# A change to a kernel

A Trainium2 kernel in raw Bass. Each change is traced through the code before it is run; then its result is given, and at the end why.

## The inputs

From the reference program:

~~~python
D_MODEL = 1024
BATCH = 1
SEQ = 256
DEPTH = 2
N_MEM = 256
D_FF = 2816
EPS = 1e-6
GLA_HEADS = 4
GLA_DK = D_MODEL // 2 // GLA_HEADS
GLA_DV = D_MODEL // GLA_HEADS
GLA_GATE_RANK = 16
GLA_GATE_TAU = 16.0
GLA_CHUNK = 64
MLA_HEADS = 8
MLA_Q_RANK = 384
MLA_KV_RANK = 256
MLA_NOPE = 128
MLA_ROPE = 64
MLA_DV = 128
ROPE_BASE = 10000.0
Q_BLOCK = 128
MEM_HEADS = 4
MEM_DH = 128
MEM_Q_WIDTH = MEM_HEADS * MEM_DH
MIX_WIDTH = D_MODEL + MEM_Q_WIDTH
GLA_WIDTHS = (GLA_HEADS * GLA_DK, GLA_HEADS * GLA_DK, GLA_HEADS * GLA_DV,
              GLA_GATE_RANK, GLA_HEADS * GLA_DV, MEM_Q_WIDTH)
GLA_IN = sum(GLA_WIDTHS)
GLA_SPLITS = tuple(int(c) for c in np.cumsum(GLA_WIDTHS)[:-1])
MLA_WIDTHS = (MLA_Q_RANK, MLA_KV_RANK, MLA_ROPE, MEM_Q_WIDTH)
MLA_IN = sum(MLA_WIDTHS)
MLA_SPLITS = tuple(int(c) for c in np.cumsum(MLA_WIDTHS)[:-1])
N_GLA = (DEPTH + 1) // 2
N_MLA = DEPTH // 2
DEPTH_2 = 1
D_MIX = D_MODEL
D_LRU = D_MIX // 2
LRU_HEADS = 8
CONV_WIDTH = 4
LRU_C = 8.0
def setup_inputs(seed=0):
    out = dict(first_inputs(seed))
    for name, value in second_inputs(seed + 1).items():
        if name != "x":
            out[name + "_2"] = value
    return out
def setup_inputs(seed=0):
    import zlib
    import numpy as np
    out = dict(_drawn_inputs(seed))
    spreads = {}
    factors = {'ffn1_norm': 3.083,
     'ffn2_norm': 3.936,
     'mem_norm': 7.709,
     'memq_norm': 8.0,
     'memk_norm': 8.0,
     'gla_out_norm': 4.093,
     'mla_q_norm': 8.0,
     'mla_kv_norm': 8.0,
     'mla_qn_norm': 8.0,
     'mla_qr_norm': 8.0,
     'mla_kn_norm': 8.0,
     'mla_kr_norm': 8.0,
     'norm1_g_2': 4.01,
     'conv_b_2': 3.542,
     'lru_ba_f_2': 29.041,
     'lru_bx_f_2': 27.014,
     'lru_ba_b_2': 33.028,
     'lru_bx_b_2': 21.443,
     'norm2_g_2': 4.974,
     'normf_g_2': 22.856}
    for name, (base, spread) in spreads.items():
        noise = np.random.default_rng([zlib.crc32(name.encode()), seed]).standard_normal(out[name].shape)
        drawn = base * np.exp(spread * noise) if base else spread * noise
        out[name] = __import__('jax').numpy.asarray(drawn.astype(out[name].dtype))
    for name, factor in factors.items():
        out[name] = (out[name] * factor).astype(out[name].dtype)
    return out
~~~

## The kernel

This version passes the check below. Parts that the changes do not touch are left out, as marked.

~~~python
from contextlib import ExitStack
import concourse.bass as bass
from concourse import mybir
import numpy as np
ALU = mybir.AluOpType
ACT = mybir.ActivationFunctionType
AX = mybir.AxisListType
F32 = mybir.dt.float32
F32R = mybir.dt.float32r
BF16 = mybir.dt.bfloat16
I32 = mybir.dt.int32
P = 128
D = 1024
KD = D // P
T = 256
TT = T // P
FF = 2816
EPS = 1e-6
HALF = 512
CW = 256
NCH = FF // CW
N_EVEN, N_ODD = (NCH + 1) // 2, NCH // 2
NFFN = 4
GH, GDK, GDV, GRANK, GC = 4, 128, 256, 16, 64
TAU = 16.0
MH, NOPE, ROPE, MDV = 8, 128, 64, 128
QR, KVR = 384, 256
EH, EDH = 4, 128
MEMW = EH * EDH
CAT = (D + MEMW) // P
DL = 512
CT = DL // P
CONV = 4
LRU_C = 8.0
# ... lines 35 to 41 stand in the diff
MIX_SLOTS = 4
NEG = -1.0e30
VROW = {}
def _pack(names):
    at = 0
    for name, n in names:
        VROW[name] = at
        at += n
    return at
NVA = _pack([("ffn1", 16), ("ffn2", 16), ("mix", 16), ("mem", 16), ("norm1", 8), ("norm2", 8), ("gla_b", 4),
             ("memq", 2), ("memk", 2), ("mlaq", 3), ("mlakv", 2), ("qn", 1), ("kn", 1), ("kr", 1), ("qr", 1),
             ("conv_w", 16), ("conv_b", 4)])
NVB = _pack([("ba_f", 4), ("ba_b", 4), ("bx_f", 4), ("bx_b", 4), ("lam_f", 4), ("lam_b", 4)])
C_ID, C_ONES, C_BLK, C_ROT, C_CAUSAL, C_GMASK, C_IOTA, C_PIDX, C_EPS, C_MEAN = 0, 128, 256, 384, 512, 640, 768, 800, 801, 802
NCONST = 930
NFOUR = 256 + 2 * T + 2 * T
def constants():
    c = np.zeros((P, NCONST), np.float32)
    i = np.arange(P)
    c[:, C_ID:C_ID + P] = np.eye(P)
    c[:, C_ONES:C_ONES + P] = 1.0
    c[:, C_BLK:C_BLK + P] = (i[:, None] // ROPE) == (i[None, :] // ROPE)
    rot = np.zeros((P, P), np.float32)
    h = ROPE // 2
    for m in range(P):
        if m % ROPE < h:
            rot[m + h, m] = -1.0
        else:
            rot[m - h, m] = 1.0
    c[:, C_ROT:C_ROT + P] = rot
    c[:, C_CAUSAL:C_CAUSAL + P] = np.where(i[None, :] <= i[:, None], 0.0, NEG)
    c[:, C_GMASK:C_GMASK + P] = (i[:, None] // GC == i[None, :] // GC) & (i[:, None] <= i[None, :])
    c[:, C_IOTA:C_IOTA + CAP] = 1.0 + np.arange(CAP)
    c[:, C_PIDX] = 1.0 + i % CAP
# ... lines 76 to 92 left out
def program(nc, A, out):
    ctx = ExitStack()
    with ctx:
        def sem(name):
            return ctx.enter_context(nc.semaphore(name))
# ... lines 98 to 112 left out
        xT = words(KD * T).rearrange("p (k t) -> p k t", k=KD)
        xn = words(TT * D).rearrange("p (t d) -> p t d", t=TT)
# ... lines 115 to 121 left out
        ident, ones = cst[:, C_ID:C_ID + P], cst[:, C_ONES:C_ONES + P]
# ... lines 123 to 125 left out
        iota, pidx, epsc = cst[:, C_IOTA:C_IOTA + CAP], cst[:, C_PIDX:C_PIDX + 1], cst[:, C_EPS:C_EPS + 1]
# ... lines 127 to 131 left out
        sq = xn.rearrange("p t d -> p (t d)")
# ... lines 133 to 151 left out
        ps = ctx.enter_context(nc.psum_tensor("ps", [P, 8, HALF], F32))
        def bank(b):
            return ps[:, b, :]
# ... lines 155 to 163 left out
        def wide(b):
            w = (1, 2, 8, 7, None, 4, 6, 3, 0, 5)[b]
            if w is None:
# ... lines 167 to 234 left out
        g_ln = sem("g_ln")
        g_diff = sem("g_diff")
        g_exp = sem("g_exp")
        g_feat = sem("g_feat")
        sT_zero = sem("sT_zero")
        r_silu = sem("r_silu")
        rg_done = sem("rg_done")
        go_ssq = sem("go_ssq")
        og_done = sem("og_done")
        sq_done = sem("sq_done")
        rs_done = sem("rs_done")
        nrm_done = sem("nrm_done")
        mx_done = sem("mx_done")
        pn_done = sem("pn_done")
        rope_done = sem("rope_done")
        lw_zero = sem("lw_zero")
        lw_loaded = sem("lw_loaded")
        upad = sem("upad")
        conv_done = sem("conv_done")
        l_exp = sem("l_exp")
        l_m2 = sem("l_m2")
        l_root = sem("l_root")
        l_ic = sem("l_ic")
        late_loaded = [sem("late_loaded0"), sem("late_loaded1")]
        four_low = sem("four_low")
        lru_full = sem("lru_full")
        lru_high = sem("lru_high")
        lru_out = sem("lru_out")
        tri_ready = sem("tri_ready")
        r_work = sem("r_work")
        r_max = sem("r_max")
        r_exp = sem("r_exp")
# ... lines 267 to 272 stand in the diff
        sge_ready = sem("sge_ready")
        es_done = sem("es_done")
        eh_done = sem("eh_done")
        tr_done = sem("tr_done")
        hT_ready = sem("hT_ready")
        peT_ready = sem("peT_ready")
        eo_act = sem("eo_act")
        eo_dve = sem("eo_dve")
        cmb_done = sem("cmb_done")
        dn_half = sem("dn_half")
        bias_done = sem("bias_done")
        out_done = sem("out_done")
        order, where = [], {}
        count = {"act": 0, "dve": 0}
        def plan(name, bnk, eng):
            count[eng] += 1
            where[name] = (len(order), bnk, eng, count[eng])
            order.append(name)
        def done(name):
            return where[name][0] + 1
        def out_of(name):
            _, _, eng, n = where[name]
            return (act_out if eng == "act" else dve_out), n
        def tbank(name):
            return bank(where[name][1])
        alt = ["act", "dve"]
        def plan_mem(L):
            for h in range(EH):
                plan(f"mk{L}.{h}", h, alt[h % 2])
                if h == 2:
                    plan(f"R{(1, 4)[L]}", 4, "dve")
            for s in range(2):
# ... lines 305 to 375 left out
                g += 1
            if s == 1:
                for t in range(TT):
                    plan(f"mlv{s}{t}", g % 8, alt[g % 2])
                    g += 1
            plan(f"rq{s}", g % 8, "dve")
            g += 1
        plan_heads("e1", EH)
        plan_heads("m", MH)
        g = 0
        for nm in [f"lx{i}" for i in range(CT)]:
            plan(nm, g % 8, "dve")
            g += 1
        plan("R6", 7, "act")
        for nm in [f"lg{i}" for i in range(CT)] + ["fo0"]:
            plan(nm, g % 8, "dve")
            g += 1
        for dr in range(2):
            for w in "ri":
                for i in range(CT):
                    plan(f"l{w}{dr}{i}", g % 8, "act")
                    g += 1
        for i in range(1, CT):
            plan(f"fo{i}", g % 8, "dve")
            g += 1
        for i in range(CT):
            for t in range(TT):
                plan(f"fa{i}{t}", g % 8, "dve")
                g += 1
        for i in range(CT):
            plan(f"fb{i}", i, "act")
# ... lines 407 to 414 stand in the diff
        plan("cum", 3, "dve")
        prev, seen = {}, {}
        for name in order:
            b = where[name][1]
            prev[name] = seen.get(b)
            seen[b] = name
        WOUT = ((4, 5, 0, 1, 2, 3), (4, 5, 0, 1, 2, 3))
        WOUT2 = (2, 3, 0, 1)
        mix_slots = []
        for L in range(2):
            mix_slots += [(f"memkv{L}", i) for i in range(4)]
            if L == 0:
                mix_slots += [("gla", c) for c in (0, 256, 512, 768, 1024, 1280, 1536, 1792, 2064, 2320, 2576, 2832,
                                                   3088, 3344)]
            else:
                mix_slots += [("mla", (0, 256)), ("mla", (256, 256)), ("mla", (512, 192)), ("mla", (704, 256)),
                              ("mla", (960, 256))]
                mix_slots += [("uq", i) for i in range(4)] + [("ukv", i) for i in range(2)]
            mix_slots += [(f"wout{L}", i) for i in WOUT[L]]
        mix_slots += [("none", 2)] + [("win2", i) for i in range(4)] + [("wout2", i) for i in WOUT2]
        LATE = [("win2", 4), ("win2", 5)]
        slot_no = {k: n for n, k in enumerate(mix_slots)}
        def mix_slot_free(eng, n):
            what, i = mix_slots[n]
            if what == "none":
                return
            if what.startswith("wout"):
                i = (*WOUT, WOUT2)[int(what[-1])].index(i)
                eng.wait_ge(wout_used, (0, CAT // 2, CAT)[("wout0", "wout1", "wout2").index(what)] + i + 1)
                return
            L = what[-1]
# ... lines 446 to 531 left out
        r_rows = xn
# ... lines 533 to 554 left out
        xe = flat(memhat)[:, 3 * HALF:3 * HALF + KD * CAP].rearrange("p (k s) -> p k s", k=KD)
        eout = flat(xT)[:, 0:2 * HALF].rearrange("p (h n) -> p h n", h=2)
# ... lines 557 to 559 left out
        S1 = v3(E0 + 72, TT, CAP)
# ... lines 561 to 567 left out
        gain2 = flat(memT)[:, KD * NE + D:KD * NE + D + KD]
# ... lines 569 to 586 left out
        def _(sp):
# ... lines 588 to 672 left out
            sp.dma_start(ident, A["const"][:, C_ID:C_ID + P]).then_inc(ident_loaded, 16)
            for t in range(TT):
                sp.dma_start(xn[:, t, :], A["x"][0][t * P:(t + 1) * P, :]).then_inc(x_loaded[t], 16)
# ... lines 676 to 704 left out
            for n, (t, h) in enumerate((t, h) for t in range(TT) for h in range(2)):
                sp.wait_ge(out_done, n + 1)
                sp.dma_start(out[0][t * P:(t + 1) * P, h * HALF:(h + 1) * HALF],
                             xn[:, t, h * HALF:(h + 1) * HALF]).then_inc(stored, 16)
# ... lines 709 to 767 left out
        def _(pe):
            def begin(name):
                if prev[name] is not None:
                    pe.wait_ge(*out_of(prev[name]))
            def end(ins):
                ins.then_inc(tile_done, 1)
# ... lines 774 to 778 left out
            def zero_y():
                for b in range(4, 8):
                    pe.matmul(bank(b), zero_bf[0:1, 0:P], zero_bf[0:1, :], start=True, stop=False,
                              skip_group_check=True)
            def ffn(f):
# ... lines 784 to 789 left out
                def gate_up_first(b):
                    if f:
                        pe.wait_ge(gu_split, NCH * f * 2 + 2)
                    for k in range(KD if f else 0):
                        if k % 2 == 0:
                            fed(n, k // 2)
                        for j in range(2):
                            for i in range(2):
                                y = ps[:, 2 * b + j, i * T:(i + 1) * T]
                                for m, (w_, x_) in enumerate(terms(b, i, j, k)):
                                    ins = pe.matmul(y, w_, x_, start=(k == i == m == 0), stop=(k == KD - 1 and m == 2),
                                                    skip_group_check=True)
                    for m in range(0 if f else 3):
                        for i in range(2):
                            pe.wait_ge((gu_hi, gu_hi, gu_split)[m], i + 1)
                            for k in range(KD):
# ... lines 806 to 810 left out
                                for j in range(2):
                                    w_, x_ = terms(b, i, j, k)[m]
                                    ins = pe.matmul(ps[:, 2 * b + j, i * T:(i + 1) * T], w_, x_, start=(k == i == m == 0),
                                                    stop=(k == KD - 1 and m == 2), skip_group_check=True)
# ... lines 815 to 817 left out
                    mean_square(n, bank(4)).then_inc(rsum_done, 1)
# ... lines 819 to 830 left out
                def down(c, b, first=False, last=False):
# ... lines 832 to 834 left out
                    for d in range(KD):
                        for j in range(2):
                            wl, wh = [w[:, j, d * P:(d + 1) * P] for w in (w_l, w_h)]
                            h_h, h_l = hi(hid)[:, b, j, :], hi(hid_lo)[:, b, j, :]
                            for m, (w_, h_) in enumerate(((wh, h_h), (wh, h_l), (wl, h_h))):
                                ins = pe.matmul(yT(d), w_, h_, start=(first and d % 2 == j == m == 0),
                                                stop=(last and j == 1 and m == 2), skip_group_check=True)
# ... lines 842 to 848 left out
                down(0, p, first=True)
# ... lines 850 to 857 left out
            def mem_turn():
                pe.wait_ge(r_done, 1)
                pe.wait_ge(mem_n, 2)
                for b in range(4):
                    begin(f"mh{b}")
                    for kk in range(2):
                        for t in range(TT):
                            k = 2 * b + kk
                            ins = pe.transpose(tbank(f"mh{b}")[:, kk * T + t * P:kk * T + (t + 1) * P],
                                               mem_rows[:, t, k * P:(k + 1) * P], ident)
                    end(ins)
# ... lines 869 to 895 left out
            def mem_kv(L, n):
                pe.wait_ge(memT_done, L + 1)
                for h in range(EH):
                    w = weights((f"memkv{L}", h // 2))
                    begin(f"mk{L}.{h}")
                    end(turned_split(f"mk{L}.{h}", w, (h % 2) * P, MEM))
                    if h == 2:
                        end(mean_square(n, tbank(f"R{n}")))
                for s in range(2):
                    w = weights((f"memkv{L}", 2 + s))
                    for t in range(TT):
                        begin(f"mv{L}.{s}{t}")
                        end(rows_split(f"mv{L}.{s}{t}", w, MEM, t))
            def piece(name):
                _, sq, _, vals, m, _ = pieces[piece_no[name]]
                begin(name)
# ... lines 912 to 916 left out
                end(ins)
            def heads(kind, scores, values, between=None):
                tag, n, causal_, _, _, before = kind
                for i in range(n + 3):
                    if i < n:
                        begin(f"{tag}.sc{i}")
                        end(scores(i, tbank(f"{tag}.sc{i}")))
                    if i == 2 and between is not None:
                        between()
                    if 2 <= i < n + 2:
                        h = i - 2
                        begin(f"{tag}.tr{h}")
                        pe.wait_ge(pn_done, before + h + 1)
                        for mt in range(TT):
                            for t in range(TT):
                                if causal_ and mt > t:
                                    continue
                                ins = pe.transpose(tbank(f"{tag}.tr{h}")[:, mt * T + t * P:mt * T + (t + 1) * P],
                                                   pp[:, h % 4, t, mt * P:(mt + 1) * P], ident)
                        end(ins)
                    if i >= 3:
                        h = i - 3
                        begin(f"{tag}.pv{h}")
                        pe.wait_ge(*out_of(f"{tag}.tr{h}"))
                        for mt in range(TT):
                            q0 = P if causal_ and mt else 0
                            ins = pe.matmul(tbank(f"{tag}.pv{h}")[:, q0:T], values[:, mt, h * P:(h + 1) * P],
                                            pT[:, h % 2, mt * T + q0:(mt + 1) * T], start=(mt == 0), stop=(mt == 1),
                                            skip_group_check=True)
                        end(ins)
# ... lines 947 to 960 left out
            def project_split(L, first, last):
                for n in range(first, last):
# ... lines 963 to 965 left out
                    for d in range(KD):
                        for j in range(2):
# ... lines 968 to 970 left out
                            for m, (c_, w_) in enumerate(((c_h, wh), (c_l, wh), (c_h, wl))):
                                ins = pe.matmul(yT(d), w_, c_, start=(n == 0 and d % 2 == j == m == 0),
                                                stop=(n == CAT // 2 - 1 and j == 1 and m == 2), skip_group_check=True)
# ... lines 974 to 976 left out
            def project_out():
                for n, s in enumerate(WOUT2):
                    pe.wait_ge(*((four_low, 2 * n + 2) if n < 2 else (lru_out, n - 1)))
                    w = weights(("wout2", s), 2)
                    for d in range(KD):
                        for j in range(2):
# ... lines 983 to 985 left out
                            for m, (m_, w_) in enumerate(((m_h, wh), (m_l, wh), (m_h, wl))):
                                ins = pe.matmul(yT(d), w_, m_, start=(n == 0 and d % 2 == j == m == 0),
                                                stop=(n == 3 and j == 1 and m == 2), skip_group_check=True)
# ... lines 989 to 992 left out
            for t in range(TT):
                pe.wait_ge(x_loaded[t], 16)
                for k in range(KD):
                    ins = pe.transpose(yT(k)[:, t * P:(t + 1) * P], xn[:, t, k * P:(k + 1) * P], ident)
# ... lines 997 to 1001 left out
            for w, c0 in (("q", 0), ("k", 512)):
                for h in range(GH):
                    wt = weights(("gla", c0 + (h // 2) * CW))
                    begin(f"{w}{h}")
                    end(turned_split(f"{w}{h}", wt, (h % 2) * P, XNT))
            begin("al")
# ... lines 1008 to 1012 left out
            end(ins)
            pe.wait_ge(alpha_loaded, 16)
            pe.wait_ge(*out_of("al"))
            for h in range(GH):
                begin(f"la{h}")
                end(pe.matmul(tbank(f"la{h}")[:, 0:T], alpha_w[0:GRANK, h * GDK:(h + 1) * GDK], al_T[0:GRANK, :],
                              start=True, stop=True))
            for w, c0 in (("v", 1024), ("r", 2064)):
                for s in range(4):
                    wt = weights(("gla", c0 + s * CW))
                    for t in range(TT):
                        begin(f"{w}{s}{t}")
                        end(rows_split(f"{w}{s}{t}", wt, XNT, t))
            for h in range(EH):
                wt = weights(("gla", 3088 + (h // 2) * CW))
                begin(f"qm0.{h}")
                end(turned_split(f"qm0.{h}", wt, (h % 2) * P, XNT))
            pe.wait_ge(g_feat, 3)
            for t in range(TT):
                begin(f"kd{t}")
                for h in range(GH):
                    ins = pe.transpose(tbank(f"kd{t}")[:, h * P:(h + 1) * P], kdec[:, h, t * P:(t + 1) * P], ident)
                end(ins)
            for t in range(TT):
                begin(f"gs{t}")
# ... lines 1038 to 1040 left out
                end(ins)
# ... lines 1042 to 1046 left out
            for n in range(3):
                t, r0 = n // 2, GC * (n % 2)
                for hp in range(2):
                    begin(f"u{n}{hp}")
# ... lines 1051 to 1054 left out
                    end(ins)
            def gla_out():
                pe.wait_ge(g_feat, 4)
                for t in range(TT):
                    pe.wait_ge(*out_of(("u01", "u21")[t]))
                    for h in range(GH):
                        name = f"go{t}{h}"
                        begin(name)
                        ins = pe.matmul(tbank(name)[:, 0:GDV], s_T[:, t, h, :], v_rows[:, t, h * GDV:(h + 1) * GDV],
                                        start=True, stop=False, skip_group_check=True)
                        for half in range(2):
                            c = 2 * t + half
                            if c:
                                q0 = t * P + half * GC
                                ins = pe.matmul(tbank(name)[half * GC:(half + 1) * GC, 0:GDV], qi[:, h, q0:q0 + GC],
                                                state[:, c - 1, h, :], start=False, stop=True, skip_group_check=True)
                        end(ins)
# ... lines 1072 to 1076 left out
            for b in range(4):
                begin(f"gt{b}")
                for kk in range(2):
                    for t in range(TT):
                        k = 2 * b + kk
                        ins = pe.transpose(tbank(f"gt{b}")[:, kk * T + t * P:kk * T + (t + 1) * P],
                                           o_rows[:, t, k * P:(k + 1) * P], ident)
                end(ins)
# ... lines 1085 to 1094 left out
            for name, c, at in (("cq0", 0, 0), ("cq1", 0, P), ("cq2", 256, 0), ("ckv0", 256, P), ("ckv1", 512, 0),
                                ("kr", 512, P)):
                w = weights(("mla", (c, 192 if c == 512 else 256)))
                begin(name)
                end(turned_split(name, w, at, XNT))
            def mem_query(h):
                w = weights(("mla", (704 + (h // 2) * CW, 256)))
                begin(f"qm1.{h}")
                end(turned_split(f"qm1.{h}", w, (h % 2) * P, XNT))
            def up_q(pr):
                mslot_landed(pe, ("uq", pr))
                w = mslot(("uq", pr))[:, 0:3 * 384].rearrange("p (k n) -> p k n", k=3)
                for h in range(2):
                    begin(f"qn{2 * pr + h}")
                    end(turned_out(f"qn{2 * pr + h}", w, h * NOPE, cq, 3))
                begin(f"qr{pr}")
                end(turned_out(f"qr{pr}", w, 2 * NOPE, cq, 3))
            def up_k(s):
                mslot_landed(pe, ("ukv", s))
                w = mslot(("ukv", s)).rearrange("p (k n) -> p k n", k=2)
                for i in range(4):
                    begin(f"kn{4 * s + i}")
                    end(turned_out(f"kn{4 * s + i}", w, i * 2 * P, ckv, 2))
            def up_v(s):
                w = mslot(("ukv", s)).rearrange("p (k n) -> p k n", k=2)
                for t in range(TT):
                    begin(f"mlv{s}{t}")
# ... lines 1122 to 1125 left out
                    end(ins)
            def turn_q(p):
                begin(f"rq{p}")
                pe.wait_ge(nrm_done, piece_no[f"nh.{p}"] + 1)
                end(pe.matmul(tbank(f"rq{p}"), rotm, flat(qr_T[:, 2 * p:2 * p + 2, :]), start=True, stop=True))
# ... lines 1131 to 1143 left out
            begin("rkr")
            pe.wait_ge(nrm_done, piece_no["nkr"] + 1)
            end(pe.matmul(tbank("rkr")[:, 0:T], rotm, krt, start=True, stop=True))
# ... lines 1147 to 1172 left out
            for k in range(KD):
                if k % 2 == 0:
                    fed(6, k // 2)
                for i in range(CT):
# ... lines 1177 to 1181 left out
                    if k == KD - 1:
                        end(ins)
            end(mean_square(6, tbank("R6")))
            def gate_or_four(w, i):
                wt = weights(("win2", (2 if w == "lg" else 4) + i // 2))
                begin(f"{w}{i}")
                end(turned_split(f"{w}{i}", wt, (i % 2) * P, XNT))
# ... lines 1189 to 1192 left out
            for dr in range(2):
                for j, w in enumerate("ri"):
                    for i in range(CT):
                        begin(f"l{w}{dr}{i}")
                        pe.wait_ge(conv_done, i + 1)
                        end(pe.matmul(tbank(f"l{w}{dr}{i}")[:, 0:T], lw[:, 2 * dr + j, i, :], conv[:, i, :],
                                      start=True, stop=True))
            for i in range(1, CT):
                gate_or_four("fo", i)
            pe.wait_ge(four_loaded, 16)
            for i in range(CT):
                pe.wait_ge(*out_of(f"fo{i}"))
                for t in range(TT):
                    begin(f"fa{i}{t}")
                    end(pe.matmul(tbank(f"fa{i}{t}")[:, 0:2 * P], four[:, i, t * P:(t + 1) * P], fc[:, 0:2 * P],
                                  start=True, stop=True))
            for i in range(CT):
                begin(f"fb{i}")
                pe.wait_ge(*out_of(f"fa{i}1"))
                for cs in range(2):
                    for t in range(TT):
                        at = 2 * P + (2 * cs + t) * T
                        ins = pe.matmul(tbank(f"fb{i}")[:, 0:T], fab[:, i, t, cs * P:(cs + 1) * P], fc[:, at:at + T],
                                        start=(cs == 0 and t == 0), stop=(cs == 1 and t == 1))
                end(ins)
            project_out()
            pe.wait_ge(rwg_done, 1)
            def logits(b):
                pe.wait_ge(x_ready, 4 * 7 + b + 1)
                for k in (2 * b, 2 * b + 1):
                    for t in range(TT):
# ... lines 1224 to 1236 stand in the diff
            begin("R7")
            pe.wait_ge(sum_done, 8)
            for t in range(TT):
                for half in range(2):
                    ins = pe.matmul(tbank("R7")[:, t:t + 1], sq[:, half * T + t * P:half * T + (t + 1) * P], mean[:, 0:1],
# ... lines 1242 to 1260 stand in the diff
            for i, (t, m, of) in enumerate(((0, tri, 0), (1, ones, 0), (1, tri, 1))):
# ... lines 1262 to 1284 stand in the diff
                        pe.wait_ge(peT_ready, e)
                    w = landed_wide(i).rearrange("p (k n) -> p k n", k=2)
                    for kk in range(2):
                        k = 2 * (i % 4) + kk
                        for j in range(NJ):
                            ins = pe.matmul(ps[j * CAP:(j + 1) * CAP, half, :], xe[:, k, :],
                                            w[:, kk, j * HALF:(j + 1) * HALF], start=(k == 0), stop=(k == KD - 1))
                    ins.then_inc(moe_used, 1)
                pe.wait_ge(eh_done, e + 1)
                for b in range(4):
                    ins = pe.transpose(bank(0)[:, b * P:(b + 1) * P],
                                       ehid.rearrange("p (q b) -> p b q", b=4)[:, b, :], ident)
                ins.then_inc(tr_done, 1)
                pe.wait_ge(sge_ready, e + 1)
                for t in range(TT):
                    ins = pe.transpose(bank(1)[:, t * P:(t + 1) * P], sge[:, t, :], ident)
                ins.then_inc(tr_done, 1)
                gather(e + 1)
                pe.wait_ge(hT_ready, e + 1)
                if q is not None:
                    pe.wait_ge(eo_act, e)
                    pe.wait_ge(eo_dve, e)
                for i in range(8, 12):
                    j = i - 8
                    w = landed_wide(i).rearrange("p (c n) -> p c n", c=4)
                    for h in range(2):
                        for c in range(4):
                            ins = pe.matmul(ps[c * CAP:(c + 1) * CAP, 2 + h, :],
                                            ehT[:, c * P + j * CAP:c * P + (j + 1) * CAP],
                                            w[:, c, h * HALF:(h + 1) * HALF], start=(j == 0), stop=(j == NJ - 1))
                        if i == 11 and h == 0:
                            ins.then_inc(dn_half, 1)
                    ins.then_inc(moe_used, 1)
                pe.wait_ge(peT_ready, e + 1)
                for h in range(2):
                    pe.wait_ge((eo_act, eo_dve)[h], e + 1)
                    for t in range(TT):
# ... lines 1322 to 1328 stand in the diff
                    expert(3 * q + 1 + r, 12 + 12 * r, q)
        @block.scalar
        def _(act):
            chain = [0]
            def link(ins):
                chain[0] += 1
                ins.then_inc(act_chain, 1)
                act.wait_ge(act_chain, chain[0])
            def feed(n, late=True):
                gname, g0 = GAINS[n]
                for b in range(4):
                    act.wait_ge(x_ready, 4 * n + b + 1)
                    if late:
                        for k in (2 * b, 2 * b + 1):
                            ins = act.activation(hi(xnT)[:, k, :], xT[:, k, :], ACT.Copy, scale=vcol(gname, g0 + k))
                        ins.then_inc(xnT_act, 1)
                    squares(b)
            def squares(b):
                act.activation(sq[:, b * 2 * T:(b + 1) * 2 * T], flat(xT[:, 2 * b:2 * b + 2, :]),
                               ACT.Square).then_inc(nsq_done, 1)
            def root(of):
                act.activation(rrow, of, ACT.Sqrt, bias=epsc).then_inc(r_root, 1)
            def feed_normed(n):
                gname, g0 = GAINS[n]
                for b in range(4):
                    act.wait_ge(xs_done, 4 * (1, 4).index(n) + b + 1)
                    for k in (2 * b, 2 * b + 1):
                        ins = act.activation(hi(xnT)[:, k, :], xs[:, k, :], ACT.Copy, scale=vcol(gname, g0 + k))
                    ins.then_inc(xnT_act, 1)
            def split_gu(f, c, b):
                gu_landed(act, f, c, b)
# ... lines 1360 to 1366 left out
            def split_mix(key):
# ... lines 1368 to 1371 left out
                if hi_before[n] is not None:
                    mix_slot_free(act, hi_before[n])
                act.activation(hi(mix_hi_part(key)), mslot(key), ACT.Copy).then_inc(mix_hi, 1)
            def split_ahead(key):
                after_next = SPLIT_AFTER.get(key)
                if after_next is not None:
                    split_mix(after_next)
            def split_cat(L, first, last):
                for s in WOUT[L][first:last]:
                    act.activation(hi(catT_hi)[:, 2 * s:2 * s + 2, :], catT[:, 2 * s:2 * s + 2, :],
                                   ACT.Copy).then_inc(cat_hi, 1)
            def ffn(f):
# ... lines 1384 to 1394 left out
                root(bank(4)[:, 0:T])
# ... lines 1396 to 1421 left out
            def evac(name, dst, src=None, func=ACT.Copy, **kw):
# ... lines 1423 to 1425 left out
                src = tbank(name)[:, 0:T] if src is None else src
# ... lines 1427 to 1440 left out
            def piece_squares(name):
                i = piece_no[name]
                _, sq, _, vals, _, _ = pieces[i]
# ... lines 1444 to 1446 left out
                for j, (v, _) in enumerate(vals):
                    ins = act.activation(sq[:, j * n:(j + 1) * n], v, ACT.Square)
                ins.then_inc(sq_done, 1)
            def piece_log(name):
                i = piece_no[name]
                _, _, rs, vals, _, inv = pieces[i]
# ... lines 1453 to 1456 left out
            def piece_root(name):
                _, _, rs, vals, _, _ = pieces[piece_no[name]]
# ... lines 1459 to 1471 left out
            def heads(kind, between={}):
                tag, n, causal_, _, at, before = kind
# ... lines 1474 to 1498 left out
            for b in range(4):
                act.wait_ge(x_ready, b + 1)
                for k in (2 * b, 2 * b + 1):
                    ins = act.activation(hi(xnT)[:, k, :], xT[:, k, :], ACT.Copy, scale=vcol(gname, g0 + k))
# ... lines 1503 to 1596 left out
            for name, c, dst in (("cq0", 0, cq[:, 0, :]), ("cq1", None, cq[:, 1, :]), ("cq2", 256, cq[:, 2, :]),
                                 ("ckv0", None, ckv[:, 0, :]), ("ckv1", 512, ckv[:, 1, :]), ("kr", None, krt)):
                if c is not None:
# ... lines 1600 to 1652 left out
            act.dma_start(gain2, A["norm2_g_2"].rearrange("(p k) -> p k", k=KD)).then_inc(gain2_loaded, 16)
# ... lines 1654 to 1660 left out
            for dr in range(2):
                r_, i_, a_, b_ = lru_bufs(dr)
                for w, buf, bias in (("r", r_, "ba"), ("i", i_, "bx")):
                    for i in range(CT):
                        evac(f"l{w}{dr}{i}", buf[:, i, :], func=ACT.Sigmoid, bias=vcol(f"{bias}_{'fb'[dr]}", i))
# ... lines 1666 to 1697 left out
            for i in range(4):
                by_k = xn[:, i // 2, :].rearrange("t (k c) -> t k c", k=KD)[:, :, (i % 2) * P // 2:(i % 2 + 1) * P // 2]
                evac(f"xr{i}", by_k, tbank(f"xr{i}").rearrange("t (c k) -> t k c", k=KD),
                     scale=rcol[:, i // 2:i // 2 + 1])
            def expert(e, first):
                act.wait_ge(moe_used, 12 * e + 4)
                act.activation(esilu, bank(0), ACT.Silu).then_inc(es_done, 1)
                act.wait_ge(tr_done, 2 * e + 1)
                act.activation(ehT, bank(0), ACT.Copy).then_inc(hT_ready, 1)
                act.wait_ge(dn_half, e + 1)
                if not first:
                    act.wait_ge(cmb_done, e)
                act.activation(eout[:, 0, :], bank(2), ACT.Copy).then_inc(eo_act, 1)
# ... lines 1711 to 1714 left out
            for n, (h, t) in enumerate((h, t) for h in range(2) for t in range(TT)):
                act.wait_ge(*((cmb_done, NE) if h and t else (y_done, 3 * NE - 2 + n)))
                act.activation(xn[:, t, h * HALF:(h + 1) * HALF], ybank[:, t, h, :], ACT.Square,
# ... lines 1718 to 1724 left out
        def _(dve):
# ... lines 1726 to 1737 left out
            def take(n, b, factor):
                xs_, y_ = xT[:, 2 * b:2 * b + 2, :], ps[:, 4 + b, :].rearrange("p (k t) -> p k t", k=2)
# ... lines 1740 to 1746 left out
            def feed(n, factor):
                for b in range(4):
                    take(n, b, factor)
                    if b:
                        low(n, b - 1, xT)
                low(n, 3, xT)
# ... lines 1753 to 1755 left out
            def normed(n):
                inverse(n).then_inc(dve_out, 1)
                dve.wait_ge(*out_of(f"R{n}"))
                for b in range(4):
                    dve.tensor_tensor(xs[:, 2 * b:2 * b + 2, :], xT[:, 2 * b:2 * b + 2, :],
                                      rrow.unsqueeze(1).broadcast_to([P, 2, T]), ALU.mult).then_inc(xs_done, 1)
# ... lines 1762 to 1773 left out
            def split_ahead(key):
                after_next = SPLIT_AFTER.get(key)
                if after_next is not None:
                    split_mix(after_next)
            def split_cat(L, first, last):
                for n in range(first, last):
# ... lines 1780 to 1800 left out
            def ffn(f):
# ... lines 1802 to 1807 left out
                def chunk(c, b, gu=True, dn=True):
                    r2 = rrow.unsqueeze(1).broadcast_to([P, 2, T])
# ... lines 1810 to 1849 left out
            def evac(name, dst, src=None):
# ... lines 1851 to 1853 left out
                dve.tensor_copy(dst, tbank(name)[:, 0:T] if src is None else src).then_inc(dve_out, 1)
# ... lines 1855 to 1865 left out
            def norm_pieces(names):
                for name in names:
                    i = piece_no[name]
                    _, _, rs, vals, _, _ = pieces[i]
# ... lines 1870 to 1874 left out
            def heads(kind, between={}):
                tag, n, causal_, cat0, at, before = kind
                for i in range(n + 3):
                    if i < n:
                        bk = tbank(f"{tag}.sc{i}")
                        dve.wait_ge(tile_done, done(f"{tag}.sc{i}"))
                        if causal_:
                            diag = bk.rearrange("p (a c) -> p a c", c=P)[:, 0:4:3, :]
                            link(dve.tensor_tensor(diag, diag, causal.unsqueeze(1).broadcast_to([P, 2, P]), ALU.add))
# ... lines 1884 to 1908 left out
            for b in range(4):
                low(0, b, xT)
# ... lines 1911 to 1937 left out
            dve.tensor_tensor(f1.rearrange("p (c s) -> p c s", s=GC), cv,
                              cv[:, :, GC // 2 - 1:GC // 2].broadcast_to([P, GH * T // GC, GC]),
                              ALU.subtract).then_inc(g_diff, 2)
            dve.tensor_tensor(flat(kdec).rearrange("p (c s) -> p c s", s=GC),
                              cv[:, :, GC - 1:GC].broadcast_to([P, GH * T // GC, GC]), cv,
# ... lines 1943 to 1945 left out
            link(dve.tensor_copy(decay.unsqueeze(2), flat(qi).rearrange("p (c s) -> p c s", s=GC)[:, :, GC - 1:GC]))
# ... lines 1947 to 1972 left out
            for t in range(TT):
                dve.wait_ge(tile_done, done(f"gs{t}"))
                dve.copy_predicated(s_T[:, t], gmask.unsqueeze(1).broadcast_to([P, GH, P]),
# ... lines 1976 to 2027 left out
            for name, c, dst in (("cq0", 0, cq[:, 0, :]), ("cq1", None, cq[:, 1, :]), ("cq2", 256, cq[:, 2, :]),
                                 ("ckv0", None, ckv[:, 0, :]), ("ckv1", 512, ckv[:, 1, :]), ("kr", None, krt)):
                if c is not None:
# ... lines 2031 to 2033 left out
            def squares(name):
                i = piece_no[name]
                _, sq_, _, vals, _, _ = pieces[i]
# ... lines 2037 to 2040 left out
                for j, (v, _) in enumerate(vals):
# ... lines 2042 to 2064 left out
            def turn_q(p):
# ... lines 2066 to 2069 left out
                dve.tensor_tensor(tp, tbank(f"rq{p}").rearrange("p (h t) -> p h t", h=2),
                                  sin.unsqueeze(1).broadcast_to([P, 2, T]), ALU.mult).then_inc(dve_out, 1)
                link(dve.tensor_tensor(q2, q2, cos.unsqueeze(1).broadcast_to([P, 2, T]), ALU.mult))
# ... lines 2073 to 2134 left out
            def four_lows(first, last):
                for i in range(first, last):
# ... lines 2137 to 2223 left out
            dve.tensor_tensor(aff, aff, small[:, 44:46].unsqueeze(2).broadcast_to([P, TT, NE]),
                              ALU.mult).then_inc(r_aff, 1)
            m8 = small[0:NE, 48:56]
            w_, src = work[0:NE, :], tbank("aft")[0:NE, 0:T]
            dve.wait_ge(tile_done, done("aft"))
            for r in range(CAP // 8):
                link(dve.max(m8, src))
                ins = dve.match_replace(w_, m8, src, -1.0)
                if r == 0:
                    ins.then_inc(dve_out, 1)
                    dve.wait_ge(*out_of("aft"))
                elif r < CAP // 8 - 1:
                    link(ins)
                else:
                    ins.then_inc(r_work, 1)
                src = w_
            dve.wait_ge(tile_done, done("slt"))
            dve.tensor_scalar(flat(mask), tbank("slt")[:, 0:TT * NE], -1.0, None, ALU.is_equal).then_inc(dve_out, 1)
            dve.wait_ge(*out_of("slt"))
            dve.wait_ge(tile_done, done("cum"))
            dve.scalar_tensor_tensor(out=slot_rows[:, :, 0:NE], in0=tbank("cum")[:, 0:TT * NE].rearrange("p (t e) -> p t e", t=TT),
                                     scalar=1.0, in1=mask, op0=ALU.add, op1=ALU.mult).then_inc(dve_out, 1)
            def tokens(e):
                dve.wait_ge(gx_done, e + 1)
                dve.tensor_tensor(xe, bank(1)[:, T:2 * T].rearrange("p (k s) -> p k s", k=KD),
                                  gain2.unsqueeze(2).broadcast_to([P, KD, CAP]), ALU.mult).then_inc(xe_ready, 1)
            def onehot(e):
                dve.tensor_tensor(S1, slot_rows[:, :, bass.ds(e, 1)].broadcast_to([P, TT, CAP]),
                                  iota.unsqueeze(1).broadcast_to([P, TT, CAP]), ALU.is_equal).then_inc(onehot_ready, 1)
            def expert(e, first=False):
                dve.wait_ge(sge_ready, e + 1)
                onehot(e + 1)
                dve.wait_ge(moe_used, 12 * e + 8)
                dve.wait_ge(es_done, e + 1)
                dve.tensor_tensor(ehid, esilu, bank(1), ALU.mult).then_inc(eh_done, 1)
                dve.wait_ge(gx_done, e + 2)
                if not first:
                    dve.wait_ge(cmb_done, e)
                dve.tensor_copy(flat(pe_T), bank(1)[:, 0:TT * P]).then_inc(peT_ready, 1)
                tokens(e + 1)
                dve.wait_ge(moe_used, 12 * e + 12)
                dve.tensor_copy(eout[:, 1, :], bank(3)).then_inc(eo_dve, 1)
# ... lines 2266 to 2272 stand in the diff
            for t in range(TT):
                dve.wait_ge(ssq_done, t + 1)
                dve.tensor_scalar(small[:, 16 + t:17 + t], small[:, 16 + t:17 + t], 1.0 / D, EPS, ALU.mult,
                                  ALU.add).then_inc(bias_done, 1)
            dve.wait_ge(normf_loaded, 16)
            for t in range(TT):
                root = small[:, 18 + t:19 + t]
                dve.wait_ge(root_done, t + 1)
                link(dve.reciprocal(root, root))
                for h in range(2):
                    cols = slice(h * HALF, (h + 1) * HALF)
                    dve.scalar_tensor_tensor(out=xn[:, t, cols], in0=ybank[:, t, h, :], scalar=root, in1=normf[:, cols],
                                             op0=ALU.mult, op1=ALU.mult).then_inc(out_done, 1)
        @block.gpsimd
        def _(pool):
            pool.memset(zero_bf[:, :], 0.0).then_inc(zero_ready, 1)
            chain = [0]
            def pool_link(ins):
                chain[0] += 1
                ins.then_inc(pool_chain, 1)
                pool.wait_ge(pool_chain, chain[0])
            def split_mix(key):
                pool.wait_ge(mix_hi, split_no[key] + 1)
                pool.wait_ge(mix_split, split_no[key])
                pool.tensor_tensor(hi(mslot(key)), mslot(key), as32(mix_hi_part(key)), ALU.subtract).then_inc(mix_split, 1)
            def norm_sum(n):
                for b in range(1, 4):
                    pool.wait_ge(nsq_done, 4 * n + b + 1)
                    pool_link(pool.tensor_tensor(sq[:, 0:2 * T], sq[:, 0:2 * T], sq[:, 2 * b * T:2 * (b + 1) * T], ALU.add))
                pool.tensor_tensor(sq[:, 0:T], sq[:, 0:T], sq[:, T:2 * T], ALU.add).then_inc(sum_done, 1)
            def mem_gain(L):
# ... lines 2304 to 2323 left out
            pool.tensor_tensor(rv, rv, gout.unsqueeze(1).broadcast_to([P, TT * GH, GDV]), ALU.mult).then_inc(rg_done, 1)
# ... lines 2325 to 2349 left out
            pool.tensor_tensor(rw, rw, vec[:, VROW["norm2"]:VROW["norm2"] + KD].unsqueeze(2).broadcast_to([P, KD, NE]),
                               ALU.mult).then_inc(rwg_done, 1)
            def gates(e):
                pool.wait_ge(onehot_ready, e + 1)
                for t in range(TT):
                    ins = pool.tensor_tensor(sge[:, t, :].rearrange("p (j s) -> p j s", s=CAP),
                                             S1[:, t, :].unsqueeze(1).broadcast_to([P, NJ, CAP]),
                                             aff[:, t, bass.ds(e, 1)].unsqueeze(2).broadcast_to([P, NJ, CAP]), ALU.mult)
# ... lines 2358 to 2389 left out
    host.update(const=constants(), rope=rope_constants(), four=fourier_constants(), vecs=vectors(host))
# ... lines 2391 to 2399 left out
~~~

## The check

Each version is built for the chip and then run in the instruction-level simulator with its race detector on. The run must end, and the outputs must be finite and agree with the reference within bounds. A version can fail by a data race, a semaphore race, a deadlock, NaN or inf, wrong values, a read of memory that it has not written, or a refusal by the build. The simulator fills memory that was never written with NaN and refuses most reads of bytes that still belong to an earlier tile.

## Change 1, to the kernel above

~~~diff
--- before.py
+++ after.py
@@ -35,7 +35,7 @@
 NE, CAP, FE = 16, 32, 2048
 WIDES = 10
 RING = 9
-WARM = 8
+WARM = (4, 2, 3)
 NJ = P // CAP
 SLOT = 2048
 FFN_SLOTS = 6
@@ -267,6 +267,8 @@
         r_aff = sem("r_aff")
         onehot_ready = sem("onehot_ready")
         gx_done = sem("gx_done")
+        gx_half = sem("gx_half")
+        xe_half = sem("xe_half")
         moe_ready = [sem(f"moe_ready{i}") for i in range(WIDES)]
         moe_used = sem("moe_used")
         xe_ready = sem("xe_ready")
@@ -407,8 +409,8 @@
         plan("R7", 3, "act")
         plan("lo", 0, "dve")
         plan("xr0", 4, "act")
+        plan("aft", 1, "dve")
         plan("xr1", 5, "act")
-        plan("aft", 1, "dve")
         plan("xr2", 6, "act")
         plan("xr3", 7, "act")
         plan("slt", 2, "dve")
@@ -1224,13 +1226,15 @@
                         ins = pe.matmul(tbank("lo")[:, t * NE:(t + 1) * NE], xT[:, k, t * P:(t + 1) * P], rw[:, k, :],
                                         start=(k == t == 0), stop=(k == KD - 1), skip_group_check=True)
                 return ins
-            def rows_back(t):
-                for h in range(2):
-                    begin(f"xr{2 * t + h}")
-                    for k in range(4):
-                        ins = pe.matmul(tbank(f"xr{2 * t + h}")[:, k * P:(k + 1) * P], xT[:, 4 * h + k, t * P:(t + 1) * P],
-                                        ident, start=(k == 0), stop=False, skip_group_check=True)
-                    end(ins)
+            def rows_back(t, h):
+                begin(f"xr{2 * t + h}")
+                for k in range(4):
+                    ins = pe.matmul(tbank(f"xr{2 * t + h}")[:, k * P:(k + 1) * P], xT[:, 4 * h + k, t * P:(t + 1) * P],
+                                    ident, start=(k == 0), stop=False, skip_group_check=True)
+                end(ins)
+            def keep_warm(n):
+                for _ in range(n):
+                    pe.matmul(bank(0)[:, 0:P], ident, ident, start=True, stop=True)
             begin("lo")
             for b in range(3):
                 logits(b)
@@ -1242,19 +1246,21 @@
                                     start=(t == half == 0), stop=(half == 1), skip_group_check=True)
             end(ins)
             end(logits(3))
-            rows_back(0)
+            rows_back(0, 0)
             pe.wait_ge(r_aff, 1)
             for t in range(TT):
                 ins = pe.transpose(tbank("aft")[0:NE, t * P:(t + 1) * P], aff[:, t, :], ident)
             end(ins)
-            rows_back(1)
-            for i in range(WARM):
-                pe.matmul(tbank("cum")[:, 0:P], ident, ident, start=True, stop=True)
+            rows_back(0, 1)
+            rows_back(1, 0)
+            rows_back(1, 1)
+            keep_warm(WARM[0])
             pe.wait_ge(r_work, 1)
             for t in range(TT):
                 ins = pe.transpose(tbank("slt")[:, t * NE:(t + 1) * NE], work[0:NE, t * P:(t + 1) * P],
                                    ident[0:NE, 0:NE])
             end(ins)
+            keep_warm(WARM[1])
             begin("cum")
             pe.wait_ge(tri_ready, 1)
             pe.wait_ge(*out_of("slt"))
@@ -1262,23 +1268,31 @@
                 ins = pe.matmul(tbank("cum")[:, t * NE:(t + 1) * NE], m, mask[:, of, :], start=(i == 0), stop=(i != 1),
                                 skip_group_check=True)
             end(ins)
+            keep_warm(WARM[2])
             for i in range(4):
                 pe.wait_ge(*out_of(f"xr{i}"))
-            def gather(e):
+            def gather(e, first=False):
                 pe.wait_ge(onehot_ready, e + 1)
                 for k in range(KD):
                     for t in range(TT):
                         ins = pe.matmul(bank(1)[:, T + k * CAP:T + (k + 1) * CAP], xn[:, t, k * P:(k + 1) * P], S1[:, t, :],
                                         start=(k == t == 0), stop=(t == TT - 1), skip_group_check=True)
+                    if first and k == KD // 2 - 1:
+                        ins.then_inc(gx_half, 1)
                 ins.then_inc(gx_done, 1)
             def expert(e, n0, q):
                 def landed_wide(i):
                     n = n0 + i
                     pe.wait_ge(moe_ready[wide_of(n)], 16 * load_turn(n) + (36 // RING * 16 * q if q is not None else 0))
                     return wide(wide_of(n))
-                pe.wait_ge(xe_ready, e + 1)
+                if q is not None:
+                    pe.wait_ge(xe_ready, e + 1)
                 for i in range(8):
                     half = i // 4
+                    if i == 0 and q is None:
+                        pe.wait_ge(xe_half, 1)
+                    if i == 2 and q is None:
+                        pe.wait_ge(xe_ready, 1)
                     if i == 0 and q is not None:
                         pe.wait_ge(hT_ready, e)
                     if i == 4 and q is not None:
@@ -1322,7 +1336,7 @@
                         ins = pe.matmul(ybank[:, t, h, :], pe_T[:, t, :], eout[:, h, :], start=False, stop=False,
                                         skip_group_check=True)
                         ins.then_inc(y_done if h == 0 or t == 0 else cmb_done, 1)
-            gather(0)
+            gather(0, first=True)
             expert(0, 0, None)
             with pe.Fori(0, 5) as q:
                 for r in range(3):
@@ -2266,7 +2280,13 @@
             dve.wait_ge(*out_of("cum"))
             onehot(0)
             dve.wait_ge(gain2_loaded, 16)
-            tokens(0)
+            dve.wait_ge(gx_half, 1)
+            dve.tensor_tensor(xe[:, 0:KD // 2, :], bank(1)[:, T:T + T // 2].rearrange("p (k s) -> p k s", s=CAP),
+                              gain2[:, 0:KD // 2].unsqueeze(2).broadcast_to([P, KD // 2, CAP]), ALU.mult).then_inc(xe_half, 1)
+            dve.wait_ge(gx_done, 1)
+            dve.tensor_tensor(xe[:, KD // 2:KD, :], bank(1)[:, T + T // 2:2 * T].rearrange("p (k s) -> p k s", s=CAP),
+                              gain2[:, KD // 2:KD].unsqueeze(2).broadcast_to([P, KD // 2, CAP]),
+                              ALU.mult).then_inc(xe_ready, 1)
             expert(0, first=True)
             with dve.Fori(1, NE) as e:
                 expert(e)
~~~

### Trace

1. The diff in order:
- `WARM` becomes a tuple `(4, 2, 3)`.
- New semaphores `gx_half` and `xe_half`.
- `plan("aft", 1, "dve")` moves from after `xr1` to before it.
- `rows_back(t)` becomes `rows_back(t, h)`, filling one bank per call (4 to 7). `keep_warm(n)` writes `bank(0)[:, 0:P]`.
- PE issue order becomes xr0, aft, xr1, xr2, xr3, 4 warm, slt, 2 warm, cum, 3 warm. The old 8 warm matmuls wrote the `cum` bank, 3.
- `gather(0, first=True)` increments `gx_half` after k=3, and `gx_done` after k=7. It writes bank 1, columns 256 to 511.
- `expert` with `q is None` waits `xe_half` at i=0 and `xe_ready` at i=2.
- DVE replaces `tokens(0)` by two multiplies, reading bank 1 columns 256:384 and 384:512 and writing `xe[:, 0:4]` and `xe[:, 4:8]`.

2. Does the plan order match the issue order? `end` increments `tile_done` in PE program order, and `done(name)` is the position in `order`. The new tail is R7, lo, xr0, aft, xr1, xr2, xr3, slt, cum. PE ends R7, then `end(logits(3))` for lo, xr0, aft, xr1, xr2, xr3, slt and cum. Both lists agree. The per-engine numbers `count["act"]` and `count["dve"]` are separate: `aft` is still the DVE tile after lo, and xr0 to xr3 keep their order among the ACT tiles. Banks and `prev` links stay as before, since no bank has two tiles swapped. This closes.

3. Can the moved xr1 block anything? The ACT loop evacuates i=0..3 in order. xr1 is issued after PE's `pe.wait_ge(r_aff, 1)`. Would ACT need to pass xr1 before `r_aff` can come? The lines before the ACT loop (1666 to 1697) are left out, so where the router's exponent stands is not printed. The evacuation scales by `rcol`, and in the printed ACT order the xr loop is followed by `expert`, whose first wait is `moe_used` at 4. No router producer is printed inside or after that loop, so no cycle shows.

4. Are the warm writes to bank 0 safe? Bank 0 held `lo`, whose logits feed `aff`. PE has waited `r_aff` at 1 before any warm matmul. The last DVE step of `aff` increments `r_aff`, and it depends on the reads of `lo`. The explicit bank 0 readers after that are `activation(esilu, bank(0), ACT.Silu)`, behind `moe_used` at 4, and `ehT`, behind `tr_done`. Expert 0's matmuls on bank 0 come later on the same engine, where the Trainium skill (TensorE) says matmuls start and complete in program order. Their start=True at k=0 covers all 512 columns in each quadrant, so the warm values vanish. `ident` is a loaded fp32 128×128 operand and the output is 512 bytes, within one bank. This closes. Removing the warm writes from bank 3 removes a hazard rather than adding one.

5. Shapes of the split. CAP=32 and T=256, so KD//2·CAP = 128 = T//2. The first read, `bank(1)[:, T:T + T // 2]`, is 256:384, i.e. k=0..3. The second is 384:512, i.e. k=4..7. The views are [P,4,32], and gain2 broadcast is [P,4,32]. Each instruction has one PSUM input and one SBUF input, which is legal for VectorE. When `gx_half` fires, k=0..3 have received t=0 and t=1, so their values are final.

6. Expert 0's consumption: i=0 uses k=0,1 and i=1 uses k=2,3, behind `xe_half`. i=2 uses k=4,5, behind `xe_ready` at 1. i=4..7 write bank 1 and come after `xe_ready`, so both DVE reads are finished. `xe_ready` counts one for e=0 as before, so the later waits `xe_ready >= e + 1` still line up. `gx_done` also keeps its count. In the Fori loop, q is not None and the wait is the original.

7. Semaphores: each of `gx_half` and `xe_half` has one increment and one wait at 1, outside any loop. No different increments can meet either wait.

8. What orders the first token multiply against the rest of the gather? PE's loop runs k=0..7, t=0..1. At k=3, t=1 the matmul carries `gx_half`. The loop goes straight on with k=4, t=0 into `bank(1)[:, 384:416]`, then through k=7, t=1 into columns 480:512. That is eight more matmuls, with no wait between them.

9. DVE meanwhile: `onehot(0)` finished before the gather could begin. `gain2_loaded` comes from an ACT DMA issued well earlier. `dve.wait_ge(gx_half, 1)` therefore releases when k=3 completes, and the multiply reads bank 1, columns 256:384, on all 128 partitions. Its only lower bound is `gx_half`. Its end is not awaited by PE until i=0 of expert 0, after the whole gather. So TensorE's eight writes and VectorE's read of bank 1 are unordered in all four quadrants.

10. Do disjoint columns save it? The Trainium skill (PSUM) says a TensorE write and a VectorE read in one bank and one 32-partition quadrant at once raise `PSUM_COLLISION`, also at disjoint columns, and that the guard must be by bank. It allows a synchronised read of a partial sum during a group, but here PE is not held while the read goes on. The halves share one 2 KiB bank: T to 2T at 4 bytes is bytes 1024 to 2047 of bank 1. The column split gives no protection.

11. Comparison with the neighbouring discipline: in the loop, the DVE copy of `bank(1)[:, 0:TT * P]` into `pe_T` needs only the sge transposes by bytes, yet it waits `gx_done` at e+2. PE then does not touch bank 1 until the next expert. The old `tokens(0)` waited `gx_done` at 1, after the whole gather. The split drops that bound for the first half only. The second half still waits `gx_done` and is clean.

12. Weighing: plan order, warm writes, shapes, counts and the `xe` hand-over all close. One fault remains: the DVE read after `gx_half`, beside PE's k=4..7 writes in bank 1. It is met at expert 0, and no wait excludes it. The values themselves would be right by bytes, so wrong numbers or NaN are not the first sign. The forecast is a bank conflict reported as a data race.

Verdict before the run: it fails with a data race (chance of passing: 7 in 100).

### Result

The version failed with a data race.

~~~text
PsumBankConflict: PSUM bank conflict (core 0): DVE READ(ps) and the earlier PE WRITE(ps) both use PSUM bank 1, partitions 0-31, and nothing orders them: the earlier instruction is PE instruction #9150 and engine DVE is only synchronized with PE instructions through #9142.
Prior Instruction I-7100 :  PE Matmult out=[dt.float32@ps_set+992:[[4096, 128], [1, 32]]] in=[dt.float32@bulk_set+36968:[[38784, 128], [1, 32]], dt.float32@keep_set+3968:[[13952, 128], [1, 128]]] start_tensor_calc=False stop_tensor_calc=True tile_size=(128, 128) tile_position=(0, 0)  update:S[gx_done]++1
Current Instruction I-10505 : DVE TensorTensor wait:S[gx_half]>=1 out=[dt.float32@keep_set+9728:[[13952, 128], [1, 128]]] in=[dt.float32@ps_set+768:[[4096, 128], [1, 128]], dt.float32@keep_set+11392:[[13952, 128], [1, 4], [0, 32]]] op=AluOpType.mult  update:S[xe_half]++1
~~~

## Trying a fix

Steps 8 to 10 found it. PE #9150 is the k=7 matmul carrying `gx_done` (ps offset 992); #9142, carrying `gx_half`, is eight earlier. DVE reads offset 768, also bank 1. The later half needs another bank; bank 2 is free once `slt` is read, and keeps the overlap.

~~~diff
--- before.py
+++ after.py
@@ -1274,8 +1274,10 @@
             def gather(e, first=False):
                 pe.wait_ge(onehot_ready, e + 1)
+                span = KD // 2 if first else KD
                 for k in range(KD):
                     for t in range(TT):
-                        ins = pe.matmul(bank(1)[:, T + k * CAP:T + (k + 1) * CAP], xn[:, t, k * P:(k + 1) * P], S1[:, t, :],
-                                        start=(k == t == 0), stop=(t == TT - 1), skip_group_check=True)
+                        ins = pe.matmul(bank(1 + k // span)[:, T + k * CAP:T + (k + 1) * CAP],
+                                        xn[:, t, k * P:(k + 1) * P], S1[:, t, :],
+                                        start=(k % span == t == 0), stop=(t == TT - 1), skip_group_check=True)
                     if first and k == KD // 2 - 1:
                         ins.then_inc(gx_half, 1)
@@ -2285,5 +2287,5 @@
                               gain2[:, 0:KD // 2].unsqueeze(2).broadcast_to([P, KD // 2, CAP]), ALU.mult).then_inc(xe_half, 1)
             dve.wait_ge(gx_done, 1)
-            dve.tensor_tensor(xe[:, KD // 2:KD, :], bank(1)[:, T + T // 2:2 * T].rearrange("p (k s) -> p k s", s=CAP),
+            dve.tensor_tensor(xe[:, KD // 2:KD, :], bank(2)[:, T + T // 2:2 * T].rearrange("p (k s) -> p k s", s=CAP),
                               gain2[:, KD // 2:KD].unsqueeze(2).broadcast_to([P, KD // 2, CAP]),
                               ALU.mult).then_inc(xe_ready, 1)
~~~

PE fills bank 2 while DVE reads bank 1, and `gx_done` guards the bank 2 read. `onehot_ready` follows DVE's read of `slt`; expert 0 writes bank 1 at i=4 and bank 2 at i=8, both after `xe_ready`. Bank 2 gets its own start at k=4, which `k % span` gives; later gathers are unchanged. The remaining risk is a second fault in the moved tiles, the warm matmuls or left-out lines, which the first stop could hide. Chance of passing: 88 in 100.

The patched version passed the check.

The pass confirms that the gather's two halves can live in banks 1 and 2 and that the hand-over through `xe_half` and `xe_ready` holds, in the simulator; the patched version was not run on a chip. The patch cures the fault without an added wait and keeps the overlap; it gives up only the second half's place in bank 1. No run tested the extra start at k=4 alone, so its need is not proven.

## Why change 1 failed

The rule that decides the case is the one on the Trainium skill's PSUM page: a TensorE write and a VectorE access must be ordered by bank and quadrant, not by bytes. That page measures errors and wrong reads for such a pair, so an overlap would harm a chip (not run). Before the change, `tokens(0)` waited `gx_done` at 1, after the whole gather.

The trace in hindsight. The forecast was right, and steps 8 to 10 decided it.

Step 4's "removes a hazard rather than adding one" is unsupported: the earlier kernel passed with its warm writes in the `cum` bank. Step 12's "The values themselves would be right by bytes" fits the simulator's view only; on a chip the PSUM page says colliding reads mostly get wrong data.

Step 3 rests on left-out ACT lines, and step 4's claim that `r_aff` follows the reads of `lo` rests on left-out DVE lines. The patched version keeps the plan order, warm writes and `xe_half` hand-over and passes, which settles those doubts for the simulator.

To carry over. When a consumer is released partway through a series of matmuls, check which PSUM bank the remaining matmuls write: disjoint columns of one bank and quadrant still conflict, so the later writes must go to another bank or to quadrants that the early reader does not read, or a wait must order the read and those writes.
